# A change to a kernel

A Trainium2 kernel in Tile for eight cores. Each change is traced through the code before it is run; then its result is given, and at the end why.

## The inputs

From the reference program:

~~~python
D_MODEL = 1024
BATCH = 1
SEQ = 256
DEPTH = 2
N_MIXERS = 2
ALPHA = (2 * DEPTH) ** 0.25
BETA = (8 * DEPTH) ** -0.25
LN_EPS = 1e-5
D_FF = 2816
GM_WIDTH = 3 * D_MODEL
GM_CHUNK = 128
GM_GROUPS = 16
GM_GCH = GM_WIDTH // GM_GROUPS
HEAD_DIM = 64
N_HEADS = D_MODEL // HEAD_DIM
N_KV = 4
HPG = N_HEADS // N_KV
CMP_BLOCK = 32
CMP_STRIDE = 16
CMP_HIDDEN = 256
SLC_BLOCK = 64
SLC_TOP = 16
WINDOW = 512
Q_BLOCK = 128
ROPE_THETA = 10000.0
NEG = -1e30
NSA_COLS = N_HEADS * HEAD_DIM + 6 * N_KV * HEAD_DIM + 3 * N_HEADS
kernel_name = 'hybrid_gmlp_nsa_macaron_deepnorm'
_first_inputs = setup_float32
_narrow_inputs = setup_float32
_drawn_inputs = setup_float32
def setup_float32(seed: int = 0) -> dict:
    key = jax.random.key(0)
    kx, k0, k1 = jax.random.split(key, 3)
    out = {'x': jax.random.normal(kx, (BATCH, SEQ, D_MODEL), jnp.float32)}
    out.update(_layer(k0, 'l0_', 0))
    out.update(_layer(k1, 'l1_', 1))
    return out
def setup_float32(seed=0):
    import zlib
    import numpy as np
    out = dict(_first_inputs(seed))
    spreads = {}
    factors = {'l0_ln1_g': 5.372,
     'l0_ln1_b': 5.1,
     'l0_gm_ln_g': 8.0,
     'l0_gm_ln_b': 8.0,
     'l0_ln2_g': 5.856,
     'l0_ln2_b': 5.371,
     'l0_ln3_g': 5.567,
     'l0_ln3_b': 5.403,
     'l1_ln1_g': 5.599,
     'l1_ln1_b': 5.219,
     'l1_nsa_cmp_pe_k': 8.0,
     'l1_nsa_cmp_w1_k': 2.751,
     'l1_nsa_cmp_pe_v': 19.074,
     'l1_ln2_g': 28.674,
     'l1_ln2_b': 27.176,
     'l1_ln3_g': 31.964,
     'l1_ln3_b': 30.361}
    for name, (base, spread) in spreads.items():
        noise = np.random.default_rng([zlib.crc32(name.encode()), seed]).standard_normal(out[name].shape)
        drawn = base * np.exp(spread * noise) if base else spread * noise
        out[name] = __import__('jax').numpy.asarray(drawn.astype(out[name].dtype))
    for name, factor in factors.items():
        out[name] = (out[name] * factor).astype(out[name].dtype)
    return out
def setup_float32(seed=0):
    out = dict(_narrow_inputs(seed))
    wider = {'l1_ln2_g': 4.68, 'l1_ln2_b': 4.68, 'l1_ln3_g': 6.34, 'l1_ln3_b': 6.35}
    for name, times in wider.items():
        mean = out[name].mean()
        out[name] = (mean + times * (out[name] - mean)).astype(out[name].dtype)
    return out
def setup_float32(seed=0):
    import zlib
    import numpy as np
    out = dict(_drawn_inputs(seed))
    spreads = {}
    factors = {}
    for name, (base, spread) in spreads.items():
        noise = np.random.default_rng([zlib.crc32(name.encode()), seed]).standard_normal(out[name].shape)
        drawn = base * np.exp(spread * noise) if base else spread * noise
        out[name] = __import__('jax').numpy.asarray(drawn.astype(out[name].dtype))
    for name, factor in factors.items():
        out[name] = (out[name] * factor).astype(out[name].dtype)
    return out
def setup_inputs():
    return {k: jnp.asarray(v).astype(jnp.bfloat16) for k, v in setup_float32(0).items()}
~~~

## The kernel

This version passes the check below.

~~~python
import math
import ml_dtypes
import numpy as np
import concourse.bass as bass
from concourse import mybir
BF = mybir.dt.bfloat16
FH = mybir.dt.float16
F32 = mybir.dt.float32
ACT = mybir.ActivationFunctionType
ALU = mybir.AluOpType
AX = mybir.AxisListType
ENG = mybir.EngineType
GROUPS = [list(range(8))]
ALPHA = 4.0 ** 0.25
EPS = 1e-5
NSUB = 6
GMW = 3072
CORES = ("core_a", "core_b", "hbm")
def input_shard_spec():
    spec = {}
    for l in (0, 1):
        for f in (1, 2):
            spec[f"l{l}_ffn{f}_w_out"] = (CORES, None)
    spec["l0_gm_ln_g"] = (CORES,)
    spec["l0_gm_ln_b"] = (CORES,)
    spec["l0_gm_w_s"] = (CORES, None, None)
    spec["l0_gm_b_s"] = (CORES, None)
    spec["l0_gm_w_out"] = (CORES, None)
    spec["l1_nsa_w_out"] = (CORES, None)
    return spec
def _consts():
    p = np.arange(128)
    n = np.arange(16)
    eye = np.eye(128, dtype=np.float32)
    causal = np.where(p[None, :] <= p[:, None], 0.0, -1e30).astype(np.float32)
    tril = (p[None, :] <= p[:, None]).astype(np.float32)
    cm = []
    for x in (0, 1):
        ok = ((16 * n + 31)[None, :] <= (128 * x + p)[:, None]) & (n < 15)[None, :]
        cm.append(np.where(ok, 0.0, -1e30).astype(np.float32))
    ce = np.concatenate([eye, 0.5 * eye, 0.25 * eye], axis=1)
    cb = np.concatenate([causal, causal.T, cm[0], cm[1]], axis=1)
    ct = np.zeros((128, 256 + 512 + 32), np.float32)
    ct[0:16, 0:128], ct[0:16, 128:256] = cm[0].T, cm[1].T
    for q in range(4):
        ct[q, 256 + 128 * q:384 + 128 * q] = 1.0
    for q in range(2):
        ct[4 + q, 768 + 16 * q:784 + 16 * q] = 1.0
    bm = ((p[:, None] % 16) == (p[None, :] % 16)).astype(np.float32) / 8.0
    cs = np.concatenate([bm, np.full((128, 1), -0.5)], axis=1)
    ep = np.zeros((3, 130), np.float32)
    ep[:, 0:128] = 1.0
    left = np.float32(EPS)
    for q in range(3):
        hi = np.float32(ml_dtypes.bfloat16(left))
        ep[q, 129] = hi
        left = np.float32(left - hi)
    freq = (10000.0 ** (-np.arange(32, dtype=np.float32) / np.float32(32))).astype(np.float32)
    cols = []
    for x in (0, 1):
        ang = (128 * x + p).astype(np.float32)[:, None] * freq[None, :]
        c, s = np.cos(ang), np.sin(ang)
        cols += [c, c, -s, s]
    angc = (16 * n + 31).astype(np.float32)[None, :] * freq[p % 32][:, None]
    cols += [np.cos(angc), np.sin(angc)]
    cols.append((p >= 31).astype(np.float32)[:, None])
    cf = np.concatenate(cols, axis=1).astype(np.float32)
    bf = ml_dtypes.bfloat16
    return dict(ce=ce.astype(bf), cb=cb.astype(bf), ct=ct.astype(bf), ep=ep.astype(bf), tr=tril.astype(bf),
                cs=cs.astype(np.float32), cf=cf)
ONCE = {"ra", "rb", "hx", "hq", "gsq", "gz", "wgt", "rr", "k1", "k2"}
ONCE |= {t + x for x in "01" for t in ("part", "gv", "gu", "rt", "qT", "sig", "nm", "nmr", "pT", "pTc", "oT")}
NSA_ORDER = "LALALALAAAhLAAAAAAAABABBBBABAhBAAABgBABBBAA" + "MBBBBLMBBMgBBMBMhNBhBBMCCC" + "CCCNCCCNCCNCCN"
NEED = {0: 0, 1: 3, 2: 11, 3: 17, 4: 26, 5: 35}
PACE = {("R", 0, 0): 4.2, ("G", 0, 0): 1.4, ("R", 0, 1): 2.8, ("S", 1, 0): 3.9, ("G", 0, 1): 1.4, ("R", 1, 0): 1.6, ("S", 1, 1): 4.5,
        ("R", 1, 1): 3.9, ("R", 2, 0): 4.6, ("R", 2, 1): 4.9, ("R", 3, 0): 4.8, ("R", 3, 1): 1.0, ("G", 3, 1): 9}
FFN_AT = {-1: 1, 3: 1, 6: 1, 10: 1, 12: 1}
AT = {0: {0: 1, 1: 1, 4: 1, 8: 1, 10: 1}, 1: {-1: 1, 1: 1, 4: 1, 5: 1, 7: 1, 8: 1}, 2: FFN_AT, 3: FFN_AT, 5: {-1: 1, 13: 1}, (2, 0): {-1: 1, 5: 1, 8: 1, 10: 1, 12: 1}}
class Kern:
    def __init__(self, tc, ins, outs):
        self.tc, self.nc, self.ins, self.out = tc, tc.nc, ins, outs[0]
    def mm(self, out, lhsT, rhs, start, stop):
        return self.nc.tensor.matmul(out, lhsT, rhs, start=start, stop=stop)
    def ps(self, shape, dt=F32, tag="mm"):
        return self.psum[tag].tile(shape, dt, name=tag, tag=tag)
    def wk(self, shape, dt, tag):
        pool = self.work1 if tag in ONCE else self.work
        return pool.tile(shape, dt, name=tag, tag=tag)
    def load(self, out, in_):
        d = self.nc.sync.dma_start(out=out, in_=in_)
        if self.gate is not None:
            info = mybir.DependencyInfo(mybir.DependencyClass.Sync, mybir.DependencyReason.DATA)
            self.tc.add_manual_dep(d.ins, self.gate.ins.name, info, reason="paced load")
    def release(self, budget, gate, upto=0):
        self.gate = gate
        while self.loads and (budget >= self.loads[0][0] - 0.5 or self.nload - len(self.loads) < upto):
            cost, go = self.loads.pop(0)
            go()
            budget -= cost
        self.gate = None
    def ffn_chunks(self, l, f):
        ins, pid = self.ins, self.pid
        src = ins[f"l{l}_ffn{f}_w_in"].rearrange("(a p) f -> p a f", p=128)
        s2 = ins[f"l{l}_ffn{f}_w_out"]
        def win(a, q):
            def go():
                if (a, q) == (0, 0):
                    self.w[f"ffn{l}{f}"] = (self.fw.tile([128, 8, 2, 352], BF, name="wi", tag="wi"),
                                            self.fw.tile([128, 3, 1024], BF, name="wo", tag="wo"))
                wi = self.w[f"ffn{l}{f}"][0]
                self.load(wi[:, a:a + 4, q, :], src[:, a:a + 4, bass.ds(pid * 352 + 2816 * q, 352)])
            return go
        def wo01():
            self.load(self.w[f"ffn{l}{f}"][1][:, 0:2, :], s2[0:256, :].rearrange("(a p) f -> p a f", p=128))
        def wo2():
            self.load(self.w[f"ffn{l}{f}"][1][0:96, 2, :], s2[256:352, :])
        return [(1.1, win(0, 0)), (1.1, win(0, 1)), (1.1, win(4, 0)), (1.1, win(4, 1)), (1.6, wo01), (0.6, wo2)]
    def gm_chunks(self):
        ins, pp, pid = self.ins, self.pers, self.pid
        wv = pp.tile([128, 8, 384], BF, name="gwv")
        wu = pp.tile([128, 8, 384], BF, name="gwu")
        wgo = pp.tile([96, 4, 1024], BF, name="gwo")
        ws = pp.tile([128, 2, 128], BF, name="gws")
        gG = pp.tile([128, 384], BF, name="gG")
        gB = pp.tile([128, 384], BF, name="gB")
        bsr = pp.tile([128, 2, 128], BF, name="bsr")
        self.nc.gpsimd.memset(bsr[:], 0.0)
        src = ins["l0_gm_w_in"].rearrange("(a p) f -> p a f", p=128)
        self.w["gm"] = (wv, wu, wgo, ws, gG, gB, bsr)
        self.small_gm = [
            lambda: (self.load(self.kt["tr"][:], self.kd["tr"][:, :]),
                     self.load(bsr[0:1, :, :], ins["l0_gm_b_s"][:, :].unsqueeze(0))),
            lambda: (self.load(ws[:], ins["l0_gm_w_s"].rearrange("g t s -> t g s")),
                     self.load(gG[:], ins["l0_gm_ln_g"][:].partition_broadcast(128))),
            lambda: None,
            lambda: None,
            lambda: self.load(gB[:], ins["l0_gm_ln_b"][:].partition_broadcast(128))]
        def win(w, a, off):
            return lambda: self.load(w[:, a:a + 4, :], src[:, a:a + 4, bass.ds(pid * 384 + off, 384)])
        return [(1.2, win(wv, 0, 3072)), (1.2, win(wv, 4, 3072)), (1.2, win(wu, 0, 0)), (1.2, win(wu, 4, 0)), (2.4, lambda: self.load(wgo[:], ins["l0_gm_w_out"].rearrange("(a p) f -> p a f", p=96)))]
    def nsa_chunks(self):
        ins, pp, pid = self.ins, self.pers, self.pid
        wn = pp.tile([128, 8, 648], BF, name="wn")
        src = ins["l1_nsa_w_in"].rearrange("(a p) f -> p a f", p=128)
        grp = pid // 2
        w1 = pp.tile([128, 2, 16, 256], BF, name="w1")
        w2 = pp.tile([128, 2, 2, 64], BF, name="w2")
        pe = pp.tile([16, 2, 128], BF, name="pe")
        wno = pp.tile([128, 1024], BF, name="wno")
        self.w["nsa"] = (wn, w1, w2, pe, wno)
        def q():
            self.load(wn[:, :, 0:128], src[:, :, bass.ds(pid * 128, 128)])
            self.load(wn[:, :, 384:390], src[:, :, bass.ds(pid * 6 + 2560, 6)])
        def kv(j, c0):
            return lambda: self.load(wn[:, :, c0:c0 + 64], src[:, :, bass.ds(grp * 64 + 1024 + 256 * j, 64)])
        self.small_nsa = []
        for k, c in enumerate("kv"):
            self.small_nsa += [
                lambda k=k, c=c: self.load(pe[:, k, :], ins[f"l1_nsa_cmp_pe_{c}"].rearrange("(j l) d -> j (l d)", l=2)),
                lambda k=k, c=c: self.load(w2[:, k], ins[f"l1_nsa_cmp_w2_{c}"].rearrange("(b p) d -> p b d", p=128))]
        for c in ("cb", "ct", "cf"):
            self.small_nsa.append(lambda c=c: self.load(self.kt[c][:], self.kd[c][:, :]))
        def cw(k, h):
            s1 = ins[f"l1_nsa_cmp_w1_{'kv'[k]}"].rearrange("(j l) d h -> (l d) j h", l=2)
            return lambda: self.load(w1[:, k, h:h + 8, :], s1[:, h:h + 8, :])
        kvs = [(0.75, kv(j, c0)) for j, c0 in ((0, 392), (1, 520), (2, 128), (4, 192), (3, 256), (5, 320))]
        return [(1.6, cw(0, 0)), (1.6, cw(0, 8))] + kvs[:2] + [(1.9, q)] + kvs[2:] + [(1.6, cw(1, 0)), (1.6, cw(1, 8))] + \
            [(0.8, lambda: self.load(wno[:], ins["l1_nsa_w_out"][:, :]))]
    def lnp_load(self, i, w):
        src = self.ins[f"l{i // 3}_ln{i % 3 + 1}_{w}"].rearrange("(g c) -> g c", c=128)
        self.load(self.lnp[:, 2 * i + "gb".index(w), :], src.unsqueeze(1).broadcast_to([8, 16, 128]))
    def setup(self):
        nc, ins, pp = self.nc, self.ins, self.pers
        self.gate = None
        self.w = {}
        kc = _consts()
        kd = {k: nc.inline_tensor(v, name="k" + k) for k, v in kc.items()}
        self.kd = kd
        kt = {k: pp.tile(list(v.shape), F32 if v.dtype == np.float32 else BF, name="t" + k) for k, v in kc.items()}
        self.kt = kt
        ce, cs, self.cb, self.cf = kt["ce"], kt["cs"], kt["cb"], kt["cf"]
        self.lnp = pp.tile([128, 12, 128], BF, name="lnp")
        xt = pp.tile([128, 2, 1024], BF, name="xt")
        xres = pp.tile([128, 2, 128], BF, name="xres")
        x = ins["x"]
        nc.sync.dma_start(out=xt[:, 0, :], in_=x[0, 0:128, :])
        self.pid = nc.sync.partition_id()
        nc.scalar.dma_start(out=ce[:], in_=kd['ce'][:, :])
        nc.scalar.preload_act_table(ACT.Silu)
        f01 = self.ffn_chunks(0, 1)
        for _, go in f01:
            go()
        nc.sync.dma_start(out=xt[:, 1, :], in_=x[0, 128:256, :])
        for X in (0, 1):
            nc.sync.dma_start(
                out=xres[:, X, :],
                in_=x[0][bass.ds(self.pid * 16 + 128 * X, 16), :].rearrange("t (g c) -> g t c", c=128))
        nc.sync.dma_start(out=cs[:], in_=kd['cs'][:, :])
        nc.sync.dma_start(out=kt['ep'][:], in_=kd['ep'][:, :])
        for w in "gb":
            self.lnp_load(0, w)
        bigs = self.gm_chunks()
        for l, f in ((0, 2), (1, 1)):
            bigs += self.ffn_chunks(l, f)
        bigs += self.nsa_chunks() + self.ffn_chunks(1, 2)
        small = list(self.small_gm)
        for q in range(1, NSUB):
            small += [lambda q=q, w=w: self.lnp_load(q, w) for w in "gb"]
            if q == 2:
                small += self.small_nsa
        self.loads = []
        for c, go in bigs:
            pair = [go] + small[:1]
            small = small[1:]
            self.loads.append((c + 0.2 * (len(pair) - 1), lambda pair=pair: [f() for f in pair]))
        self.nload = len(self.loads)
        self.ident = ce[:, 0:128]
        self.halfI = ce[:, 128:256]
        self.quartI = ce[:, 256:384]
        self.identh = pp.tile([128, 128], FH, name="identh")
        self.causal = self.cb[:, 0:128]
        self.causalT = self.cb[:, 128:256]
        self.cmask = [self.cb[:, 256 + 16 * X:272 + 16 * X] for X in (0, 1)]
        ct = kt["ct"]
        self.cmaskT = [ct[0:16, 128 * X:128 * X + 128] for X in (0, 1)]
        self.rowsel = [ct[:, 256 + 128 * q:384 + 128 * q] for q in range(4)]
        self.rowselc = [ct[:, 768 + 16 * q:784 + 16 * q] for q in range(2)]
        self.tril = kt["tr"][:]
        self.bm = cs[:, 0:128]
        self.mhalf = cs[:, 128:129]
        self.ep1 = kt["ep"][:, 0:128]
        self.epsc = kt["ep"][:, 128:130]
        cf = self.cf
        self.cos = [cf[:, 128 * X:128 * X + 64] for X in (0, 1)]
        self.sin = [cf[:, 128 * X + 64:128 * X + 128] for X in (0, 1)]
        self.cosc = cf[:, 256:272]
        self.sinc = cf[:, 272:288]
        self.anym = cf[:, 288:289]
        def zt(shape, name, dt=BF, val=0.0):
            t = pp.tile(shape, dt, name=name)
            nc.gpsimd.memset(t[:], val)
            return t
        if NSUB > 4:
            self.KC2 = pp.tile([128, 2, 256], BF, name="KC2")
            self.hk = zt([128, 2, 16], "hk", FH)
            self.hv = zt([128, 2, 16], "hv", FH)
            self.Kc = zt([128, 2, 16], "Kc", FH)
            self.VC = zt([16, 65], "VC", BF, 1.0)
            self.nmr = [zt([128, 128], f"nmr{X}") for X in (0, 1)]
            self.KS = zt([128, 2, 2, 256], "KS", FH)
            self.VS = zt([128, 2, 2, 65], "VS", BF, 1.0)
        for t in self.gst:
            nc.gpsimd.memset(t[:, 8, 0:1], 0.0)
            nc.gpsimd.memset(t[:, 8, 1:2], EPS * GMW * GMW)
        warm = pp.tile([128, 512], BF, name="warm")
        nc.vector.memset(warm[:], 0.0)
        self.warm = warm
        self.heat(10)
        nc.vector.tensor_copy(self.identh[:], self.ident)
        self.xt, self.xres = xt, xres
        self.x0T = pp.tile([128, 2, 8, 128], BF, name="x0T")
        self.res = [None, None]
    def heat(self, n):
        wp = self.ps([128, 512])
        for _ in range(n):
            self.mm(wp[:], self.warm[:, 0:128], self.warm[:], True, True)
    def xT0(self, X):
        nc = self.nc
        for h in range(2):
            tp = self.ps([128, 4, 128], BF, "s")
            for g in range(4):
                nc.tensor.transpose(tp[:, g, :], self.xt[:, X, (4 * h + g) * 128:(4 * h + g + 1) * 128], self.ident)
            if h == 0:
                nc.vector.tensor_copy(self.x0T[:, X, 0:4, :], tp[:])
            else:
                nc.scalar.copy(self.x0T[:, X, 4:8, :], tp[:])
    def split_residual(self, xf, X):
        nc = self.nc
        hi = self.wk([128, 128], BF, f"rhi{X}")
        lo = self.wk([128, 128], BF, f"rlo{X}")
        nc.scalar.mul(hi[:], xf, ALPHA)
        nc.vector.scalar_tensor_tensor(lo[:], xf, ALPHA, hi[:], ALU.mult, ALU.subtract)
        self.res[X] = (hi, lo)
    def xs(self, i, X, g):
        if i == 0:
            return self.x0T[:, X, g, :]
        a = self.ag[i - 1][X][:, g // 4]
        q = g % 4
        if i in (1, 4):
            return a.rearrange("p r (t g) -> p (r t) g", g=4)[:, :, q]
        return a[:, :, q * 16:(q + 1) * 16]
    def bcast(self, pairs, **kw):
        sem = self.sems[self.nsem]
        self.nsem += 1
        n = sum(self.cc.remote_dma_broadcast_einops(d, s, remote_sem=sem, **kw) for d, s in pairs)
        self.cc.wait_inc(sem, n, acquire=[d for d, _ in pairs])
    def rsdt(self, i):
        return FH if i < 5 else BF
    def rsv(self, i, X):
        ap = self.rs[i][X][:]
        return ap if i < 5 else ap.bitcast(BF)
    def out_proj(self, i, X, terms):
        nc = self.nc
        part = self.wk([128, 1024], self.rsdt(i), f"part{X}")
        o = [self.ps([128, 256]) for _ in range(4)]
        nt = len(terms)
        first = nt - 1 if nt == 3 else nt // 2
        e = 2
        order = [(n, k) for n in range(e) for k in range(first)] + [(n, k) for n in range(e) for k in range(first, nt)]
        order += [(n, k) for n in range(e, 4) for k in range(nt)]
        sem = self.sems[self.nsem]
        self.nsem += 1
        inc = 0
        rs = self.rsv(i, X)
        for q, (n, k) in enumerate(order):
            l, r = terms[k]
            self.mm(o[n][:], l, r[:, n * 256:(n + 1) * 256], k == 0, k == nt - 1)
            if k == nt - 1:
                c = n * 256
                if n % 2 or (n and (i, X) == (4, 0)):
                    g = nc.scalar.copy(part[:, c:c + 256], o[n][:])
                else:
                    nc.vector.tensor_copy(part[:, c:c + 256], o[n][:])
                if n % 2:
                    hf = n // 2
                    inc += self.cc.remote_dma_broadcast_einops(
                        rs[64 * hf:64 * hf + 64], part[:, 512 * hf:512 * hf + 512], remote_sem=sem,
                        rearrange="R (S t) (g c) -> S (g t) R c", sizes={"t": 16, "g": 4})
            if q % 2 and q < len(order) - 1:
                yield
        self.cc.wait_inc(sem, inc, acquire=[rs])
        self.release(PACE.get(("R", i, X), 9), g)
    def hmul(self, h, hT, b, tanh=False):
        nc = self.nc
        m = (128, 128, 96)[b]
        sg = self.wk([128, 128], F32, "sg")
        if tanh:
            nc.scalar.activation(sg[0:m], h[0][0:m], ACT.Tanh, scale=0.5)
            nc.vector.scalar_tensor_tensor(sg[0:m], sg[0:m], 1.0, h[0][0:m], ALU.add, ALU.mult)
            nc.vector.tensor_mul(hT[0:m, b, :], sg[0:m], h[1][0:m])
            return
        nc.scalar.activation(sg[0:m], h[0][0:m], ACT.Silu)
        nc.vector.tensor_mul(hT[0:m, b, :], sg[0:m], h[1][0:m])
    def ffn(self, i, X, l, f):
        wi, wo = self.w[f"ffn{l}{f}"]
        hT = self.wk([128, 3, 128], BF, f"hT{X}")
        for b in range(3):
            m = (128, 128, 96)[b]
            h = [self.ps([128, 128]), self.ps([128, 128])]
            for q in range(2):
                for g in range(8):
                    self.mm(h[q][0:m, :], wi[:, g, q, b * 128:b * 128 + m], self.xs(i, X, g), g == 0, g == 7)
                    if g == 3 or (g == 7 and q == 0):
                        yield
            self.hmul(h, hT, b, i == 5)
            yield
        terms = [(hT[0:m, b, :], wo[0:m, b, :]) for b, m in enumerate((128, 128, 96))]
        yield from self.out_proj(i, X, terms)
    def ffn0_in(self, X, a):
        wi, _ = self.w["ffn01"]
        if a == 0:
            self.h0 = getattr(self, "h0", {})
            self.h0[X] = [self.ps([128, 2, 128], F32, t) for t in (("mm", "mm", "mm"), ("mm", "mm", "y"))[X]]
        for q in range(2):
            for b in range(3):
                m = (128, 128, 96)[b]
                for g in range(a, a + 4):
                    self.mm(self.h0[X][b][0:m, q, :], wi[:, g, q, b * 128:b * 128 + m], self.xs(0, X, g),
                            g == 0 and q == 0, g == 7 and q == 1)
    def ffn0_out(self, X):
        _, wo = self.w["ffn01"]
        hT = self.wk([128, 3, 128], BF, f"hT{X}")
        for b in range(3):
            self.hmul([self.h0[X][b][:, q, :] for q in (0, 1)], hT, b)
        yield from self.out_proj(0, X, [(hT[0:m, b, :], wo[0:m, b, :]) for b, m in enumerate((128, 128, 96))])
    def gm_pre(self):
        nc = self.nc
        wv, wu, wgo, ws, gG, gB, bsr = self.w["gm"]
        wm = self.pers.tile([128, 2, 128], BF, name="gwm")
        self.gwT = self.pers.tile([128, 2, 128], BF, name="gwT")
        for g in range(2):
            nc.vector.tensor_mul(wm[:, g, :], ws[:, g, :], self.tril)
        tp = self.ps([128, 2, 128], BF, "s")
        for g in range(2):
            nc.tensor.transpose(tp[:, g, :], wm[:, g, :], self.ident)
        nc.vector.tensor_copy(self.gwT[:], tp[:])
        self.one0 = self.pers.tile([128, 96], BF, name="one0")
        nc.gpsimd.memset(self.one0[:], 0.0)
        nc.gpsimd.memset(self.one0[0:1, :], 1.0)
    def gm(self, i, X):
        nc = self.nc
        wv, wu, wgo, ws, gG, gB, bsr = self.w["gm"]
        vp = self.ps([128, 384])
        for g in range(8):
            self.mm(vp[:], self.xs(i, X, g), wv[:, g, :], g == 0, g == 7)
            if g == 3:
                yield
        v = self.wk([128, 384], F32, f"gv{X}")
        st = self.wk([128, 2], F32, f"gst{X}")
        sq = self.wk([128, 384], F32, "gsq")
        nc.scalar.activation(v[:], vp[:], ACT.Gelu_apprx_tanh, accum_out=st[:, 0:1])
        gt = nc.vector.scalar_tensor_tensor(sq[:], v[:], float(GMW), v[:], ALU.mult, ALU.mult, accum_out=st[:, 1:2])
        self.bcast([(self.gst[X][:, 0:8, :], st[:])], repeat="R p f -> S p R f")
        vg = self.wk([128, 384], FH, "gz")
        nc.gpsimd.tensor_mul(vg[:], v[:], gG[:])
        self.release(PACE[("S", i, X)], gt)
        yield
        u = self.wk([96, 4, 128], F32, f"gu{X}")
        for j in range(4):
            if (j, X) == (0, 0):
                self.gm_pre()
            if j % 2 == 0:
                up = self.ps([96, 2, 128])
            for g in range(8):
                self.mm(up[:, j % 2, :], wu[:, g, j * 96:(j + 1) * 96], self.xs(i, X, g), g == 0, g == 7)
                if j == 2 and g == 3:
                    yield
            if j % 2:
                nc.scalar.activation(u[:, j - 1:j + 1, :], up[:], ACT.Gelu_apprx_tanh)
            if j == 1:
                s2 = self.wk([128, 2], F32, "gs2")
                nc.vector.tensor_reduce(s2[:], self.gst[X][:].rearrange("p r k -> p k r"), AX.X, ALU.add)
                va = self.wk([128, 1], F32, "gva")
                nc.vector.scalar_tensor_tensor(va[:], s2[:, 0:1], s2[:, 0:1], s2[:, 1:2], ALU.mult, ALU.subtract, reverse1=True)
                rs = self.wk([128, 1], F32, "grs")
                nc.gpsimd.tensor_tensor(rs[:], va[:], self.mhalf, ALU.pow)
                ns = self.wk([128, 1], F32, "gns")
                nc.vector.tensor_scalar(ns[:], s2[:, 0:1], -1.0, None, ALU.mult)
            if j == 2:
                wS = self.wk([128, 2, 128], FH, "gwS")
                wM = self.wk([128, 2, 128], FH, "gwM")
                nc.vector.tensor_scalar(wS[:], self.gwT[:], rs[:, 0:1], float(GMW), ALU.mult, ALU.mult)
                nc.vector.tensor_scalar(wM[:], self.gwT[:], rs[:, 0:1], ns[:, 0:1], ALU.mult, ALU.mult)
            if j < 3:
                yield
        sp = self.ps([96, 4, 128])
        for j in range(4):
            cs = slice(j * 96, (j + 1) * 96)
            self.mm(sp[:, j, :], gB[:, cs], self.gwT[:, j // 2, :], j == 0, False)
            self.mm(sp[:, j, :], self.one0[:], bsr[:, j // 2, :], False, False)
        yield
        for j in range(4):
            cs = slice(j * 96, (j + 1) * 96)
            self.mm(sp[:, j, :], vg[:, cs], wS[:, j // 2, :], False, False)
            self.mm(sp[:, j, :], gG[:, cs], wM[:, j // 2, :], False, j == 3)
        yield
        if X == 1:
            nc.scalar.preload_act_table(ACT.Silu)
        uv = self.wk([96, 4, 128], BF, f"guv{X}")
        for j in (0, 2):
            nc.vector.tensor_mul(uv[:, j:j + 2, :], sp[:, j:j + 2, :], u[:, j:j + 2, :])
        self.heat(2)
        yield
        yield from self.out_proj(i, X, [(uv[:, j, :], wgo[:, j, :]) for j in range(4)])
    def nsa_pre(self, part):
        nc, pp = self.nc, self.pers
        wn, w1, w2, pe, wno = self.w["nsa"]
        if part == 0:
            self.peT = pp.tile([128, 2, 16], BF, name="peT")
            self.cbias = pp.tile([128, 4], F32, name="cbias")
            tp = self.ps([128, 2, 16], BF, "s")
            for k in range(2):
                nc.tensor.transpose(tp[:, k, :], pe[:, k, :], self.ident[0:16, 0:16])
            nc.vector.tensor_copy(self.peT[:], tp[:])
            self.w2kd = pp.tile([128, 2, 2, 64], BF, name="w2kd")
            self.w2kr = pp.tile([128, 2, 2, 64], BF, name="w2kr")
            self.w2v = pp.tile([128, 2, 64], BF, name="w2v")
            nc.gpsimd.tensor_scalar(self.w2v[:], w2[:, 1], 0.5, 0.0, ALU.mult, ALU.add)
            for h in range(2):
                nc.gpsimd.tensor_scalar(self.w2kd[:, :, h, :], w2[:, 0], 0.5, 0.0, ALU.mult, ALU.add)
                nc.gpsimd.tensor_scalar(self.w2kr[:, :, h, 0:32], w2[:, 0, :, 32:64], -0.5, 0.0, ALU.mult, ALU.add)
                nc.gpsimd.tensor_scalar(self.w2kr[:, :, h, 32:64], w2[:, 0, :, 0:32], 0.5, 0.0, ALU.mult, ALU.add)
        else:
            for c0 in (392, 520):
                nc.gpsimd.tensor_copy(wn[:, :, c0 + 64:c0 + 128], wn[:, :, c0:c0 + 64])
    def nsa_bias(self, part):
        nc = self.nc
        w1 = self.w["nsa"][1]
        bp = self.ps([128, 2], F32, "s")
        for hb in range(2):
            for j in range(16):
                self.mm(bp[:, hb:hb + 1], w1[:, part, j, hb * 128:(hb + 1) * 128], self.peT[:, part, j:j + 1], j == 0, j == 15)
        nc.vector.tensor_copy(self.cbias[:, 2 * part:2 * part + 2], bp[:])
    def nsa(self, i, X):
        nc = self.nc
        wn, w1, w2, pe, wno = self.w["nsa"]
        pr = self.ps([128, 512])
        for g in range(8):
            self.mm(pr[:, 0:390], self.xs(i, X, g), wn[:, g, 0:390], g == 0, g == 7)
            if g % 4 == 3:
                yield "p"
        rt = self.wk([128, 3, 128], FH, f"rt{X}")
        ra = self.wk([128, 4, 64], F32, "ra")
        rb = self.wk([128, 4, 64], F32, "rb")
        pv = pr[:, 0:256].rearrange("p (h d) -> p h d", d=64)
        cb = self.cos[X].unsqueeze(1).broadcast_to([128, 4, 64])
        sb = self.sin[X].unsqueeze(1).broadcast_to([128, 4, 64])
        nc.vector.tensor_tensor(ra[:], pv, cb, ALU.mult)
        nc.vector.tensor_tensor(rb[:, :, 0:32], pv[:, :, 32:64], sb[:, :, 0:32], ALU.mult)
        nc.vector.tensor_tensor(rb[:, :, 32:64], pv[:, :, 0:32], sb[:, :, 32:64], ALU.mult)
        yield "r"
        nc.vector.tensor_add(rt[:, 0, :].rearrange("p (h d) -> p h d", d=64), ra[:, 0:2, :], rb[:, 0:2, :])
        for h in range(2):
            nc.vector.tensor_add(rt[:, 1:3, 64 * h:64 * h + 64], ra[:, 2:4, :], rb[:, 2:4, :])
        yield "r"
        kc = self.ps([128, 2, 128])
        for k in range(2):
            for g in range(8):
                self.mm(kc[:, k, :], wn[:, g, 392 + 128 * k:520 + 128 * k], self.xs(i, X, g), g == 0, g == 7)
            if k == 0:
                yield "k"
        nc.scalar.copy(self.KC2[0:64, :, 128 * X:128 * X + 128], kc[0:64])
        if X == 0:
            nc.scalar.copy(self.KC2[64:128, :, 0:127], kc[64:128, :, 1:128])
        else:
            nc.scalar.copy(self.KC2[64:128, :, 127:255], kc[64:128])
        yield "v"
        n0, cnt = ((0, 7), (7, 8))[X]
        hp = self.ps([128, 4, 16])
        for k in range(2):
            for hb in range(2):
                for j in range(16):
                    a = 16 * n0 + 2 * j
                    self.mm(hp[:, 2 * k + hb, 0:cnt], w1[:, k, j, hb * 128:(hb + 1) * 128],
                            self.KC2[:, k, a:a + 16 * (cnt - 1) + 1:16], j == 0, j == 15)
            if k == 0:
                nc.scalar.copy(self.VS[:, :, X, 0:64], pr[:, 256:384].rearrange("p (b d) -> p b d", d=64))
                sig = self.wk([128, 3, 2], F32, f"sig{X}")
                nc.scalar.activation(sig[:], pr[:, 384:390].rearrange("p (h b) -> p b h", b=3), ACT.Tanh, scale=0.5)
                nc.gpsimd.tensor_scalar(sig[:], sig[:], 0.5, 0.5, ALU.mult, ALU.add)
                if X == 0:
                    nc.gpsimd.tensor_scalar(sig[:, 0, :], sig[:, 0, :], self.anym, 0.0, ALU.mult, ALU.add)
                yield "c"
                tq = self.ps([128, 128], FH, "s")
                nc.tensor.transpose(tq[:], rt[:, 0, :], self.identh[:])
                tp = self.ps([128, 2, 128], FH)
                for s in range(2):
                    nc.tensor.transpose(tp[:, s, :], rt[:, 1 + s, :], self.identh[:])
                qT = self.wk([128, 128], FH, f"qT{X}")
                nc.scalar.mul(qT[:], tq[:], 0.125)
                ks = slice(128 * X, 128 * X + 128)
                for h in range(2):
                    nc.scalar.copy(self.KS[64 * h:64 * h + 64, :, h, ks], tp[64 * h:64 * h + 64])
                yield "t"
        hx = self.wk([128, 4, 16], F32, "hx")
        hq = self.wk([128, 4, 16], F32, "hq")
        c4 = (slice(None), slice(None), slice(0, cnt))
        nc.vector.tensor_tensor(hx[c4], hp[c4], self.cbias[:].unsqueeze(2).to_broadcast([128, 4, cnt]), ALU.add)
        nc.vector.scalar_tensor_tensor(hq[c4], hx[c4], 0.044715, hx[c4], ALU.mult, ALU.mult)
        nc.vector.scalar_tensor_tensor(hq[c4], hq[c4], 1.0, hx[c4], ALU.add, ALU.mult)
        nc.scalar.activation(hq[c4], hq[c4], ACT.Tanh, scale=0.7978845608028654)
        yield "d"
        nc.vector.scalar_tensor_tensor(self.hk[:, :, n0:n0 + cnt], hq[:, 0:2, 0:cnt], 1.0, hx[:, 0:2, 0:cnt], ALU.add, ALU.mult)
        nc.vector.scalar_tensor_tensor(self.hv[:, :, n0:n0 + cnt], hq[:, 2:4, 0:cnt], 1.0, hx[:, 2:4, 0:cnt], ALU.add, ALU.mult)
        yield "d"
        nk = 128 * (X + 1)
        nm = self.wk([128, 6], BF, f"nm{X}")
        sc = []
        for b in range(2):
            sc.append(self.ps([128, 2, 256]))
            for h in range(2):
                self.mm(sc[b][:, h, 0:nk], qT[:], self.KS[:, b, h, 0:nk], h == 0, False)
            self.mm(sc[b][:, :, nk - 128:nk], self.ident, self.causal.unsqueeze(1).broadcast_to([128, 2, 128]), False, True)
            if b == 0:
                nc.vector.tensor_reduce(nm[:, 0:2], sc[0][:, :, 0:nk], AX.X, ALU.max, negate=True)
                yield "s"
        yield "S"
        pT = self.wk([128, 2, 4, 128], BF, f"pT{X}")
        sTs = {}
        def key_major():
            nc.vector.tensor_reduce(nm[:, 2:4], sc[1][:, :, 0:nk], AX.X, ALU.max, negate=True)
            for kb in range(X, -1, -1):
                sT = sTs[kb] = self.ps([128, 4, 128])
                for b in range(2):
                    for h in range(2):
                        q = 2 * b + h
                        self.mm(sT[:, q, :], self.KS[:, b, h, kb * 128:kb * 128 + 128], qT[:], q == 0, False)
                if kb == X:
                    self.mm(sT[:], self.ident, self.causalT.unsqueeze(1).broadcast_to([128, 4, 128]), False, False)
        if X == 0:
            key_major()
            yield "q"
        ck = self.ps([128, 2, 16])
        for q, wq in enumerate((self.w2kd, self.w2kr)):
            for hb in range(2):
                self.mm(ck[:, q, :], wq[:, hb].rearrange("p h d -> p (h d)"), self.hk[:, hb, :], q == 0 and hb == 0,
                        q == 1 and hb == 1)
        cv = self.ps([16, 64], F32, "s")
        for hb in range(2):
            self.mm(cv[:], self.hv[:, hb, :], self.w2v[:, hb, :], hb == 0, hb == 1)
        k1 = self.wk([128, 16], F32, "k1")
        k2 = self.wk([128, 16], F32, "k2")
        nc.vector.tensor_mul(k1[:], ck[:, 0, :], self.cosc)
        nc.vector.tensor_mul(k2[:], ck[:, 1, :], self.sinc)
        for h in range(2):
            hs = slice(64 * h, 64 * h + 64)
            nc.vector.tensor_add(self.Kc[hs, h, :], k1[hs], k2[hs])
        nc.scalar.copy(self.VC[:, 0:64], cv[:])
        yield "k"
        if X == 1:
            key_major()
            yield "q"
        scc = self.ps([128, 2, 16], F32, "s")
        for h in range(2):
            self.mm(scc[:, h, :], qT[:], self.Kc[:, h, :], h == 0, False)
        self.mm(scc[:], self.ident, self.cmask[X].unsqueeze(1).broadcast_to([128, 2, 16]), False, True)
        nc.vector.tensor_reduce(nm[:, 4:6], scc[:], AX.X, ALU.max, negate=True)
        yield "c"
        nr = self.ps([6, 128], F32, "s")
        self.mm(nr[:], nm[:], self.ident, True, True)
        nmr = self.nmr[X]
        nc.scalar.copy(nmr[0:6, :], nr[:])
        sTc = self.ps([16, 2, 128])
        for h in range(2):
            self.mm(sTc[:, h, :], self.Kc[:, h, :], qT[:], h == 0, False)
        self.mm(sTc[:], self.ident[0:16, 0:16], self.cmaskT[X].unsqueeze(1).broadcast_to([16, 2, 128]), False, False)
        yield "m"
        for kb in range(X, -1, -1):
            for q in range(4):
                self.mm(sTs[kb][:, q, :], self.rowsel[q], nmr[:], False, q == 3)
            nc.scalar.activation(pT[:, kb], sTs[kb][:], ACT.Exp)
            if kb:
                yield "e"
        for h in range(2):
            self.mm(sTc[:, h, :], self.rowselc[h], nmr[:], False, h == 1)
        pTc = self.wk([16, 2, 128], BF, f"pTc{X}")
        nc.scalar.activation(pTc[:], sTc[:], ACT.Exp)
        yield "e"
        o = self.ps([128, 3, 2, 65])
        for kb in range(X, -1, -1):
            for b in range(2):
                for h in range(2):
                    self.mm(o[:, 1 + b, h, :], pT[:, kb, 2 * b + h, :], self.VS[:, b, kb, :], kb == X and b == 0 and h == 0, False)
        yield "o"
        for h in range(2):
            self.mm(o[:, 0, h, :], pTc[:, h, :], self.VC[:], False, h == 1)
        r = self.wk([128, 3, 2], F32, "rr")
        nc.vector.reciprocal(r[:], o[:, :, :, 64])
        nc.vector.tensor_mul(r[:], r[:], sig[:])
        yield "w"
        wo = self.wk([128, 3, 2, 64], FH, "wgt")
        nc.vector.tensor_tensor(wo[:], o[:, :, :, 0:64], r[:].unsqueeze(3).to_broadcast([128, 3, 2, 64]), ALU.mult)
        yield "w"
        op = self.ps([128, 128])
        for b in range(3):
            self.mm(op[:], wo[:, b].rearrange("p h d -> p (h d)"), self.identh[:], b == 0, b == 2)
        oT = self.wk([128, 128], FH, f"oT{X}")
        nc.vector.tensor_copy(oT[:], op[:])
        yield "O"
        yield from self.out_proj(i, X, [(oT[:], wno[:])])
    def ln(self, i, X, last):
        nc = self.nc
        y = self.ps([128, 128], F32, "y")
        hi, lo = self.res[X]
        self.mm(y[:], self.ident, hi[:], True, False)
        self.mm(y[:], self.ident, lo[:], False, False)
        yield
        lam = self.ident if i in (1, 4) else self.quartI if i == 5 else self.halfI
        rs = self.rsv(i, X)
        for r in range(8):
            self.mm(y[:], lam, rs[:, r, :], False, r == 7)
        if last:
            yield
        bst = self.wk([128, 6], F32, "bst")
        sums = self.wk([128, 2], F32, "sums")
        nc.vector.bn_stats(bst[:], y[:])
        nc.vector.bn_aggr(sums[:], bst[:])
        nc.vector.scalar_tensor_tensor(sums[:, 1:2], sums[:, 0:1], sums[:, 0:1], sums[:, 1:2], ALU.mult, ALU.add)
        st = self.ps([128, 2], F32, "s")
        self.mm(st[:], self.ep1, self.epsc, True, False)
        yield
        self.mm(st[:], self.bm, sums[:], False, True)
        mu = self.wk([128, 1], F32, "mu")
        nc.vector.tensor_copy(mu[:], st[:, 0:1])
        va = self.wk([128, 1], F32, "va")
        nc.vector.scalar_tensor_tensor(va[:], mu[:], mu[:, 0:1], st[:, 1:2], ALU.mult, ALU.subtract, reverse1=True)
        rstd = self.wk([128, 1], F32, "rstd")
        nc.gpsimd.tensor_tensor(rstd[:], va[:], self.mhalf, ALU.pow)
        z = self.wk([128, 128], F32, "z")
        nc.vector.scalar_tensor_tensor(z[:], y[:], mu[:, 0:1], self.lnp[:, 2 * i, :], ALU.subtract, ALU.mult)
        yield
        xb = self.wk([128, 128], BF if last else FH, "xbl" if last else "xb")
        nc.vector.scalar_tensor_tensor(xb[:], z[:], rstd[:, 0:1], self.lnp[:, 2 * i + 1, :], ALU.mult, ALU.add)
        if last:
            for h, eng in ((0, nc.scalar), (1, nc.sync)):
                c = slice(512 * h, 512 * h + 512)
                self.bcast([(self.fin[X][:, c], xb[64 * h:64 * h + 64, :])], repeat="R (g t) c -> S (R t) (g c)", sizes={"g": 4, "t": 16})
                eng.dma_start(out=self.out[0, X * 128:(X + 1) * 128, c], in_=self.fin[X][:, c])
            return
        yield
        tp = self.ps([128, 128], FH, "s")
        nc.tensor.transpose(tp[:], xb[:], self.identh[:])
        xo = self.wk([128, 2, 64], FH, f"xo{X}")
        tv = tp[:].rearrange("c (h f) -> c h f", h=2)
        if (i, X) == (0, 1):
            gt = nc.scalar.copy(xo[:].rearrange("c h (t g) -> c h g t", g=4), tv.rearrange("c h (g t) -> c h g t", g=4))
        elif i in (0, 3):
            gt = nc.vector.tensor_copy(xo[:].rearrange("c h (t g) -> c h g t", g=4), tv.rearrange("c h (g t) -> c h g t", g=4))
        elif (i, X) in ((1, 0), (4, 1)):
            gt = nc.scalar.copy(xo[:], tv)
        else:
            gt = nc.vector.tensor_copy(xo[:], tv)
        ag = self.ag[i][X]
        self.bcast([(ag[:, h], xo[:, h, :]) for h in (0, 1)], repeat="R p f -> S p R f")
        self.release(PACE.get(("G", i, X), 0), gt)
        yield
        xf = self.wk([128, 128], F32, "xf")
        nc.vector.scalar_tensor_tensor(xf[:], z[:], rstd[:, 0:1], self.lnp[:, 2 * i + 1, :], ALU.mult, ALU.add)
        self.split_residual(xf[:], X)
        yield
    def stage(self, i, X):
        if X == 0:
            self.release(0, None, NEED[i])
        if i == 1:
            return self.gm(i, X)
        if i == 4:
            return self.nsa(i, X)
        return self.ffn(i, X, i // 3, 1 + (i % 3) // 2)
    def run(self):
        nc = self.nc
        def weave(main, side, at):
            for k in [-1] + list(range(99)):
                if k >= 0 and next(main, 0) == 0:
                    break
                for _ in range(at.get(k, 0)):
                    next(side, None)
            for _ in side:
                pass
        last = NSUB - 1
        self.xT0(0)
        self.ffn0_in(0, 0)
        self.ffn0_in(0, 4)
        weave(self.ffn0_out(0), iter(()), {})
        self.split_residual(self.xres[:, 0, :], 0)
        self.xT0(1)
        self.split_residual(self.xres[:, 1, :], 1)
        weave(self.ffn(0, 1, 0, 1), self.ln(0, 0, last == 0), AT[0])
        nc.scalar.preload_act_table(ACT.Gelu_apprx_tanh)
        table = {3: ACT.Exp}
        for i in range(1, NSUB):
            at = AT.get(i)
            if i == 4:
                gens = {"L": self.ln(3, 1, False), "A": self.stage(4, 0), "B": self.stage(4, 1), "M": self.ln(4, 0, last == 4)}
                if last > 4:
                    gens["C"], gens["N"] = self.stage(5, 0), self.ln(4, 1, False)
                for c in NSA_ORDER + "CN" * 30 + "M" * 2:
                    if c in "gh":
                        self.heat(" gh".index(c))
                    elif c in gens:
                        next(gens[c], None)
            else:
                if i == 5:
                    self.heat(2)
                else:
                    weave(self.stage(i, 0), self.ln(i - 1, 1, False), AT.get((i, 0), at))
                if i == 2 and last > 3:
                    self.nsa_pre(0)
                if i == 3 and last > 3:
                    self.release(0, None, 21)
                    self.nsa_pre(1)
                    self.nsa_bias(0)
                weave(self.stage(i, 1), self.ln(i, 0, i == last), at)
                if i == 3 and last > 3:
                    self.release(0, None, NEED[4])
                    self.nsa_bias(1)
            if i in table and i < last:
                nc.scalar.preload_act_table(table[i])
        self.heat(4)
        for _ in self.ln(last, 1, True):
            pass
    def go(self):
        tc, nc = self.tc, self.nc
        with tc.sbuf_pool(name="pers", bufs=1) as self.pers, tc.sbuf_pool(name="work", bufs=2) as self.work, \
                tc.sbuf_pool(name="fw", bufs=3) as self.fw, tc.sbuf_pool(name="work1", bufs=1) as self.work1, \
                tc.psum_pool(name="pmm", bufs=5) as pmm, tc.psum_pool(name="py", bufs=1) as py, \
                tc.psum_pool(name="psm", bufs=2) as psm:
            self.psum = {"mm": pmm, "y": py, "s": psm}
            pp = self.pers
            two = [[pp.tile([128, 8, 128], FH, name=f"rs{i}{X}") for X in (0, 1)] for i in range(2)]
            self.rs = [two[i % 2] for i in range(NSUB)]
            twog = [[pp.tile([128, 2, 8, 64], FH, name=f"ag{i}{X}") for X in (0, 1)] for i in range(2)]
            self.ag = [twog[i % 2] for i in range(NSUB - 1)]
            self.fin = [pp.tile([128, 1024], BF, name=f"fin{X}") for X in (0, 1)]
            self.gst = [pp.tile([128, 9, 2], F32, name=f"gstr{X}") for X in (0, 1)]
            shared = [t[:] for row in two for t in row] + [t[:, h] for row in twog for t in row for h in (0, 1)] + [t[:, 512 * h:512 * h + 512] for t in self.fin for h in (0, 1)]
            n = 4 * NSUB + 2
            if NSUB > 1:
                shared += [t[:, 0:8, :] for t in self.gst]
                n += 2
            with tc.collective(replica_groups=GROUPS, shared_outs=shared, sems=n) as self.cc:
                self.sems, self.nsem = self.cc.sems, 0
                with tc.manual_schedule(engines={ENG.PE, ENG.Activation, ENG.DVE, ENG.Pool, ENG.SP}):
                    self.setup()
                    self.run()
def kernel(tc, ins, outs):
    Kern(tc, ins, outs).go()
~~~

## The check

Each version is built for the chip and then run in the instruction-level simulator with its race detector on. The run must end, and the outputs must be finite and agree with the reference within bounds. A version can fail by a data race, a semaphore race, a deadlock, NaN or inf, wrong values, a read of memory that it has not written, or a refusal by the build. The simulator fills memory that was never written with NaN and refuses most reads of bytes that still belong to an earlier tile. Tile gives a tile its slot at its first write; tiles of one tag take their slots in the order in which the code first writes them, while other ready work may be reordered; a deadlock over slots is found when the kernel is built.

## Change 1, to the kernel above

~~~diff
--- before.py
+++ after.py
@@ -72,7 +72,7 @@
 ONCE |= {t + x for x in "01" for t in ("part", "gv", "gu", "rt", "qT", "sig", "nm", "nmr", "pT", "pTc", "oT")}
 NSA_ORDER = "LALALALAAAhLAAAAAAAABABBBBABAhBAAABgBABBBAA" + "MBBBBLMBBMgBBMBMhNBhBBMCCC" + "CCCNCCCNCCNCCN"
 NEED = {0: 0, 1: 3, 2: 11, 3: 17, 4: 26, 5: 35}
-PACE = {("R", 0, 0): 4.2, ("G", 0, 0): 1.4, ("R", 0, 1): 2.8, ("S", 1, 0): 3.9, ("G", 0, 1): 1.4, ("R", 1, 0): 1.6, ("S", 1, 1): 4.5,
+PACE = {("R", 0, 0): 4.2, ("G", 0, 0): 1.4, ("R", 0, 1): 2.8, ("S", 1, 0): 3.9, ("G", 0, 1): 1.4, ("R", 1, 0): 1.6, ("S", 1, 1): 3.2,
         ("R", 1, 1): 3.9, ("R", 2, 0): 4.6, ("R", 2, 1): 4.9, ("R", 3, 0): 4.8, ("R", 3, 1): 1.0, ("G", 3, 1): 9}
 FFN_AT = {-1: 1, 3: 1, 6: 1, 10: 1, 12: 1}
 AT = {0: {0: 1, 1: 1, 4: 1, 8: 1, 10: 1}, 1: {-1: 1, 1: 1, 4: 1, 5: 1, 7: 1, 8: 1}, 2: FFN_AT, 3: FFN_AT, 5: {-1: 1, 13: 1}, (2, 0): {-1: 1, 5: 1, 8: 1, 10: 1, 12: 1}}
@@ -274,13 +274,16 @@
                 nc.vector.tensor_copy(self.x0T[:, X, 0:4, :], tp[:])
             else:
                 nc.scalar.copy(self.x0T[:, X, 4:8, :], tp[:])
-    def split_residual(self, xf, X):
-        nc = self.nc
-        hi = self.wk([128, 128], BF, f"rhi{X}")
-        lo = self.wk([128, 128], BF, f"rlo{X}")
-        nc.scalar.mul(hi[:], xf, ALPHA)
-        nc.vector.scalar_tensor_tensor(lo[:], xf, ALPHA, hi[:], ALU.mult, ALU.subtract)
-        self.res[X] = (hi, lo)
+    def split_residual(self, xf, X, parts="hl"):
+        nc = self.nc
+        if "h" in parts:
+            hi = self.wk([128, 128], BF, f"rhi{X}")
+            lo = self.wk([128, 128], BF, f"rlo{X}")
+            nc.scalar.mul(hi[:], xf, ALPHA)
+            self.res[X] = (hi, lo)
+        if "l" in parts:
+            hi, lo = self.res[X]
+            nc.vector.scalar_tensor_tensor(lo[:], xf, ALPHA, hi[:], ALU.mult, ALU.subtract)
     def xs(self, i, X, g):
         if i == 0:
             return self.x0T[:, X, g, :]
@@ -380,13 +383,16 @@
         self.gwT = self.pers.tile([128, 2, 128], BF, name="gwT")
         for g in range(2):
             nc.vector.tensor_mul(wm[:, g, :], ws[:, g, :], self.tril)
-        tp = self.ps([128, 2, 128], BF, "s")
-        for g in range(2):
-            nc.tensor.transpose(tp[:, g, :], wm[:, g, :], self.ident)
-        nc.vector.tensor_copy(self.gwT[:], tp[:])
+        self.wm = wm
         self.one0 = self.pers.tile([128, 96], BF, name="one0")
         nc.gpsimd.memset(self.one0[:], 0.0)
         nc.gpsimd.memset(self.one0[0:1, :], 1.0)
+    def gm_tr(self):
+        nc = self.nc
+        tp = self.ps([128, 2, 128], BF, "s")
+        for g in range(2):
+            nc.tensor.transpose(tp[:, g, :], self.wm[:, g, :], self.ident)
+        nc.vector.tensor_copy(self.gwT[:], tp[:])
     def gm(self, i, X):
         nc = self.nc
         wv, wu, wgo, ws, gG, gB, bsr = self.w["gm"]
@@ -394,6 +400,8 @@
         for g in range(8):
             self.mm(vp[:], self.xs(i, X, g), wv[:, g, :], g == 0, g == 7)
             if g == 3:
+                if X == 0:
+                    self.gm_pre()
                 yield
         v = self.wk([128, 384], F32, f"gv{X}")
         st = self.wk([128, 2], F32, f"gst{X}")
@@ -407,8 +415,8 @@
         yield
         u = self.wk([96, 4, 128], F32, f"gu{X}")
         for j in range(4):
-            if (j, X) == (0, 0):
-                self.gm_pre()
+            if (j, X) == (1, 0):
+                self.gm_tr()
             if j % 2 == 0:
                 up = self.ps([96, 2, 128])
             for g in range(8):
@@ -687,6 +695,8 @@
                 self.bcast([(self.fin[X][:, c], xb[64 * h:64 * h + 64, :])], repeat="R (g t) c -> S (R t) (g c)", sizes={"g": 4, "t": 16})
                 eng.dma_start(out=self.out[0, X * 128:(X + 1) * 128, c], in_=self.fin[X][:, c])
             return
+        if (i, X) == (4, 0):
+            self.heat(2)
         yield
         tp = self.ps([128, 128], FH, "s")
         nc.tensor.transpose(tp[:], xb[:], self.identh[:])
@@ -731,8 +741,9 @@
         self.ffn0_in(0, 0)
         self.ffn0_in(0, 4)
         weave(self.ffn0_out(0), iter(()), {})
-        self.split_residual(self.xres[:, 0, :], 0)
+        self.split_residual(self.xres[:, 0, :], 0, "h")
         self.xT0(1)
+        self.split_residual(self.xres[:, 0, :], 0, "l")
         self.split_residual(self.xres[:, 1, :], 1)
         weave(self.ffn(0, 1, 0, 1), self.ln(0, 0, last == 0), AT[0])
         nc.scalar.preload_act_table(ACT.Gelu_apprx_tanh)
@@ -761,7 +772,7 @@
                     self.nsa_bias(0)
                 weave(self.stage(i, 1), self.ln(i, 0, i == last), at)
                 if i == 3 and last > 3:
-                    self.release(0, None, NEED[4])
+                    self.release(0, None, 28)
                     self.nsa_bias(1)
             if i in table and i < last:
                 nc.scalar.preload_act_table(table[i])
~~~

### Trace

1. The diff, hunk by hunk.
 - PACE `("S", 1, 1)` goes from 4.5 to 3.2. This changes how many paced loads leave at that point and which gate they carry.
 - `split_residual` gains `parts`. Tags `rhi{X}` and `rlo{X}` and `self.res[X]` are touched.
 - `gm_pre` loses its transposes and stores `self.wm`. The new `gm_tr` holds them (PSUM tag "s", `gwT`).
 - `gm` calls `gm_pre` at `g == 3` when X is 0.
 - `gm` calls `gm_tr` at `(j, X) == (1, 0)`.
 - `ln` adds `self.heat(2)` for `(4, 0)`, which takes one tile of tag "mm".
 - `run` splits the X=0 residual into "h" before `xT0(1)` and "l" after it.
 - `self.release(0, None, 28)` replaces `NEED[4]`, which is 26.

2. Load table for the PACE change. `bigs` holds 5 gm loads (0-4), 6 of ffn02 (5-10), 6 of ffn11 (11-16), 12 nsa (17-28) and 6 of ffn12 (29-34). In nsa, 17-18 are `w1` k=0, 19-20 are columns 392 and 520, 21 is q, 22-25 are kv, 26-27 are `w1` k=1 and 28 is `wno`. The small loads ride on 0-21: 0 tr and bsr, 1 ws and gG, 4 gB, 5-8 lnp1 and lnp2, 9-12 pe and w2, 13-15 cb, ct and cf, 16-21 lnp3 to lnp5.

3. Running `while self.loads and (budget >= self.loads[0][0] - 0.5 ...`:
 - R(0,0) 4.2 takes 0, 1, 2. G(0,0) takes 3. R(0,1) takes 4.
 - S(1,0) 3.9 takes 5, 6, 7. G(0,1) takes 8. R(1,0) 1.6 takes 9 (1.8-0.5=1.3). Ten are gone.
 - S(1,1) at 3.2 takes 10 (left 2.4), 11 (1.1) and 12 (-0.2): 13 gone. Before the change it took 13 as well.
 - R(1,1) 3.9 takes 13 and 14, leaving about 1.3 against 1.8-0.5=1.3 for load 15. Rounding decides, so 15 or 16 are gone.
 - From 15: R(2,0) 4.6 takes 15, 16, 17 (18 gone). R(2,1) 4.9 takes 18, 19, 20 (21 gone). R(3,0) 4.8 takes 21 to 25 (26 gone). R(3,1) 1.0 cannot take 26, since 1.6-0.5=1.1.
 - From 16: 19, then 23, then 27 gone.

4. Does any reader now come before its load in program order?
 - `nsa_pre(0)` runs after `stage(2, 0)` and needs loads 9-12. At least 18 are gone.
 - `nsa_pre(1)` and `nsa_bias(0)` need 17-20. `release(0, None, 21)` stands in front of them.
 - `stage(3, 0)` needs 11-16, and at least 21 are gone.
 - `nsa_bias(1)` reads `w1[:, part, j, ...]` with part 1, which is loads 26 and 27. Under the old bound of 26 they would be missing on the first branch of step 3. The loop now runs while `self.nload - len(self.loads) < upto` with upto 28, so 26 and 27 are both issued first. The raised bound closes the hole the smaller budget opens.

5. Is `wno` (28) issued before the nsa `out_proj`? The `gens` dictionary calls `self.stage(5, 0)` before any generator is advanced. `stage` is a plain function and performs `self.release(0, None, NEED[i])` with 35 at once. So 28-34 are issued there, ungated. The fourth `wi`/`wo` tile takes one of three slots, and ffn01's reads finished long before. Loads 26 and 27 write a part of `w1` that nothing has accessed, and `self.gate` is None for them. No write-read pair is left unordered, and no load waits on a later instruction.

6. Residual split. "h" allocates both tiles, runs `nc.scalar.mul(hi[:], xf, ALPHA)` and stores the pair. "l" fetches the same pair and writes `lo`. Between them `xT0(1)` writes only "s" PSUM tiles and `x0T`. Does the delayed first write of `rlo0` upset slots? That tag has two slots and this is its first tile. The other callers use the default "hl", so both branches run and `hi` is bound. The first reader of `lo` is `ln(0, 0)`, woven after both calls. Closed.

7. `gm_pre` earlier. It reads `ws` and `self.tril`, loads 1 and 0, both gone by R(0,0) and covered by NEED[1]=3 at `stage(1, 0)`. Their gate is an `out_proj(0, 0)` evacuation copy, earlier than this point, so the Vector queue waits for nothing behind it. `wm` is written on VectorE in SBUF, and both tensor inputs start at partition 0. `one0` is memset on GpSimd in SBUF, and its reader is the later `sp` loop. `self.w["gm"]` exists since `setup`.

8. `gm_tr` at j=1, X=0. `self.wm` was set at g=3 of the same generator, so the name exists. The first readers of `gwT` are `wS` and `wM` at j=2, and the next are the `sp` matmuls. All are after the copy in code order, also for X=1. Does the "s" tag have room? It has two slots; the woven `ln(0, 1)` can hold one `st` across a yield, and its transpose tile is read within its own step. `tp` is filled and copied within `gm_tr`, so at most two are live. Bank question: `up` is open across the call, with its j=0 group closed. The j=1 start matmul clears bits in `up`'s bank only. The Trainium skill's PSUM page says first_mm clears bits and leaves data, so the j=0 columns survive. `tp` has its own bank. Closed.

9. The added `heat(2)` in `ln(4, 0)` takes an "mm" tile, of which five exist. Could all five be held by tiles read only later? The heat sits before the fourth yield, so it runs on M's fourth call. Counting `NSA_ORDER`: the first part gives 12 B and 23 A calls, and A's 23rd ends its `out_proj`. Then come M1, B13-B16, L, M2, B17, B18, M3, g, B19, B20, M4.

10. For B (X=1): call 14 writes both `sT` tiles, 16 writes `sTc`, 17 and 18 exponentiate them, 19 writes `o`, 20 finishes it and takes reciprocals, 21 reads `o` for `wo`, and 22 writes `op`. At M4 only `o` is live in "mm"; `pr`, `kc`, `hp`, `sc`, `ck`, `sT` and `sTc` have had their last reads. Four slots are free, and A's four output tiles were copied out. `y` is in its own pool. The heat matmuls read `warm`, memset in `setup`, with start and stop both true, and nothing reads the result. Each operand is bf16 in SBUF, with 512 fp32 output columns, one bank. No deadlock.

11. Nothing in the diff alters `self.nsem`, a shared buffer, a broadcast or a `wait_inc`. The number of yields in `gm` and `ln` is unchanged, so the weaving indices still line up. SBUF growth is nil, because `gwm`, `gwT` and `one0` existed before. Arithmetic is unchanged; only places move.

12. Weighing: the riskiest change is the smaller budget, which on the step 3 count leaves `w1` k=1 unloaded at `nsa_bias(1)`. `self.release(0, None, 28)` closes it. The next is the heat tile, closed by the live count in step 10. No fault was found, so the forecast is that the version passes.

Verdict before the run: it passes the check (chance of passing: 95 in 100).

### Result

The version passed the check.

## Why change 1 passed

A near version read memory that it had not written, or went out of bounds:

~~~text
concourse.bass_interp.WorkerFailure: Worker process crashed during simulation: 1 (exit code 1), 2 (exit code 1), 3 (exit code 1), 4 (exit code 1), 5 (exit code 1), 6 (exit code 1), 7 (exit code 1), 8 (exit code 1)
Worker 1 raised RuntimeError: Attempt to read data for sbuf tensor w1_171 (id: 38) accessed memory that's uninitialized
(The other workers' errors are in this exception's `raised`, and on stderr.)
~~~

From that version to this one:

~~~diff
--- before.py
+++ after.py
@@ -773,5 +773,5 @@
                 weave(self.stage(i, 1), self.ln(i, 0, i == last), at)
                 if i == 3 and last > 3:
-                    self.release(0, None, NEED[4])
+                    self.release(0, None, 28)
                     self.nsa_bias(1)
             if i in table and i < last:
~~~

`nsa_bias(1)` multiplies `w1[:, part, j, hb * 128:(hb + 1) * 128]` with part 1. Only `cw(1, 0)` and `cw(1, 8)` write that half, and they are entries 26 and 27 of `self.loads`, counting from 0. The release loop goes on while `self.nload - len(self.loads) < upto`, so a bound of 28 issues entries 0 to 27 before the bias matmuls are written. Tile then orders those matmuls after the two DMAs.

The near version had `NEED[4]`, which is 26, in that one place. That bound guarantees entries 0 to 25 only, and the budgets there had taken no more. Its matmuls therefore preceded, in the code, the loads of their operand, and all eight workers stopped; worker 1 named `w1_171` as uninitialized. The message names the tensor and not the reader; part 1 in `nsa_bias(1)` is the likely reader, since part 0 is entries 17 and 18, which `release(0, None, 21)` covers.

The rule comes from the code and the message: a paced load must be issued in the code before the first reader of its bytes. The kernel before the change also had 26 here; with 4.5 at `("S", 1, 1)` its budgets likely had already taken 26 and 27.

On a chip. No chip run of this version is shown, and a pass in the simulator leaves that open.

The trace in hindsight. The forecast was right. Step 4 decided it: 26 and 27 "would be missing on the first branch of step 3", and the new bound issues them. The near run does not settle the doubt step 3 left to rounding: with 27 gone, entry 27 would still be missing under a bound of 26, and `w1` would be partly unloaded on that branch too. In double precision 3.9-1.3-1.3 falls just below 1.3, so load 15 is not taken and the first branch is the real one.

Step 3 holds in "Before the change it took 13 as well": at 4.5, after 10, 11 and 12 the budget is 4.5-0.8-1.3-1.3=1.1, and load 13 needs 1.3-0.5=0.8, so 14 were gone.

The count in step 9 holds, since the first string has 12 B and 23 A, and step 10's call numbers rest on it.

To carry over. When a pacing budget of queued weight loads is cut, replay the release loop and check that the bound before each reader covers the index of the last load that reader needs.
